# A change to a kernel

A Trainium2 kernel in raw Bass. Each change is traced through the code before it is run; then its result is given, and at the end why.

## The inputs

From the reference program:

~~~python
D_MODEL = 1024
BATCH = 1
SEQ = 256
DEPTH = 2
GRID_W = 64
CTX_LEN = 256
HEAD_DIM = 64
NORM_EPS = 1e-6
POOL_WIDTH = D_MODEL // 4
POOL_WINDOWS = (2, 4, 8, 16)
POOL_GROUP = POOL_WIDTH // 4
GLA_WIDTH = D_MODEL // 4
GLA_DK = 64
GLA_DV = 64
GLA_HEADS = GLA_WIDTH // GLA_DV
GLA_GATE_RANK = 16
GLA_GATE_NORM = 16.0
GLA_CHUNK = 64
ATTN_WIDTH = D_MODEL // 2
ATTN_Q_HEADS = ATTN_WIDTH // HEAD_DIM
ATTN_KV_HEADS = ATTN_Q_HEADS // 4
ATTN_KV_WIDTH = ATTN_KV_HEADS * HEAD_DIM
Q_BLOCK = 128
ROPE_THETA = 10000.0
MLP_HIDDEN = 4 * D_MODEL
IN_SIZES = (POOL_WIDTH,
            GLA_HEADS * GLA_DK, GLA_HEADS * GLA_DK,
            GLA_WIDTH, GLA_WIDTH,
            GLA_GATE_RANK, GLA_GATE_RANK,
            ATTN_WIDTH, ATTN_KV_WIDTH, ATTN_KV_WIDTH)
IN_WIDTH = sum(IN_SIZES)
MIX_WIDTH = POOL_WIDTH + GLA_WIDTH + ATTN_WIDTH
N_MIXERS = 2
RMS_EPS = 1e-6
L2_EPS = 1e-6
GDN_HEADS = 8
GDN_DK = 128
GDN_DV = 128
GDN_CONV = 4
GDN_CHUNK = 64
N_DIL_GROUPS = 3
def setup_inputs(seed=0):
    out = dict(first_inputs(seed))
    for name, value in second_inputs(seed + 1).items():
        if name != "x":
            out[name + "_2"] = value
    return out
def setup_inputs(seed=0):
    import zlib
    import numpy as np
    out = dict(_drawn_inputs(seed))
    spreads = {}
    factors = {'g_mix': 2.881,
     'b_gate': 7.24,
     'g_gla': 7.588,
     'g_q': 8.0,
     'g_k': 8.0,
     'norm_mix_2': 4.828,
     'norm_ffn_2': 5.134,
     'gdn_norm_w_2': 8.0,
     'dil_q_norm_2': 23.267,
     'dil_k_norm_2': 21.939}
    for name, (base, spread) in spreads.items():
        noise = np.random.default_rng([zlib.crc32(name.encode()), seed]).standard_normal(out[name].shape)
        drawn = base * np.exp(spread * noise) if base else spread * noise
        out[name] = __import__('jax').numpy.asarray(drawn.astype(out[name].dtype))
    for name, factor in factors.items():
        out[name] = (out[name] * factor).astype(out[name].dtype)
    return out
~~~

## The kernel

This version passes the check below. Parts that the changes do not touch are left out, as marked.

~~~python
from contextlib import ExitStack
import numpy as np
import concourse.bass as bass
from concourse import mybir
F32 = mybir.dt.float32
F32R = mybir.dt.float32r
U8 = mybir.dt.uint8
ALU = mybir.AluOpType
ACT = mybir.ActivationFunctionType
AX = mybir.AxisListType
D = 1024
UW = 2080
# ... lines 13 to 17 left out
LAG = 3
LEVELS = (1, 2, 4, 8, 16, 32, 64)
NEG = 1.0e30
class Signal:
    def __init__(self, sem, by=1):
        self.sem, self.by, self.n, self.at = sem, by, 0, {}
    def up(self, keys):
        self.n += self.by
        for k in keys:
            self.at[k] = self.n
# ... lines 28 to 35 left out
class Engine:
# ... lines 37 to 40 left out
    def wait_ge(self, signal, key):
        if self.eng is None:
            return
        v = signal.at[key]
        if self.held.get(signal, 0) < v:
            self.held[signal] = v
            self.eng.wait_ge(signal.sem, v)
# ... lines 48 to 79 left out
class Ring:
    def __init__(self, *banks):
        self.set(*banks)
    def set(self, *banks):
        self.banks, self.n = banks, 0
    def next(self):
        self.n += 1
        return self.banks[(self.n - 1) % len(self.banks)]
class Banks:
    def __init__(self, aps):
        self.aps, self.bank, self.before, self.had = aps, {}, {}, {}
    def take(self, key, ring):
        b = ring.next()
# ... lines 93 to 102 left out
def weave(*streams):
    live = [[0.0, 1.0 / n, g] for g, n in streams]
    while live:
        x = min(live, key=lambda y: y[0])
        x[0] += x[1]
        if next(x[2], live) is live:
            live = [y for y in live if y is not x]
def run(*streams):
    for g in streams:
        for _ in g:
            pass
# ... lines 114 to 119 left out
def program(nc, T, out):
    ctx = ExitStack()
    with ctx:
# ... lines 123 to 151 left out
        gring, ring, oring, aring, lring, pring = [Ring(0) for _ in range(6)]
# ... lines 153 to 159 left out
        at = [0]
        def small(n):
            a = at[0]
            at[0] += n
            assert at[0] <= 1744
# ... lines 165 to 204 left out
        act_mod, pe_mod, dve_mod = signal("mod_row"), signal("mod_turn"), signal("mod_col")
# ... lines 206 to 216 left out
        def wait_free(key):
# ... lines 218 to 220 left out
            for s in signals:
                if ("free", had) in s.at:
# ... lines 223 to 289 left out
                        kk = t.k0 - ws[0][2] + k
                        pe.wait_ge(dve_w, ("lo", t.i, 2 * k // t.nk))
                        need(kk, ti)
                        lh, ll = lhs(kk, ti)
                        m = pe.matmul3(o, lh, ll, hi[:, k, :], lo[:, k, :], kk == 0, kk == nk - 1)
                    said = [("used", t.i)] if ti == tls[-1] else []
                    if c == len(ws) - 1:
                        said.append(("acc", key, ti))
                    if said:
                        m.then_inc(pe_gemm, *said)
                    yield
        def act_rows(key, ws, tls, evac=None):
            for c, w in enumerate(ws):
                for ti in tls:
                    if ti == tls[0]:
                        act_splits(tile_of[w[0], w[1], w[2], w[4]])
                    if c == len(ws) - 1 and evac:
                        evac(ti)
                    yield
        def dve_rows(key, ws, tls, evac=None):
            for c, w in enumerate(ws):
                for ti in tls:
                    if ti == tls[0]:
                        dve_splits(tile_of[w[0], w[1], w[2], w[4]])
                    if c == len(ws) - 1 and evac:
                        evac(ti)
                    yield
        def pool_rows(key, ws, tls, evac=None):
            for c, w in enumerate(ws):
                for ti in tls:
                    if c == len(ws) - 1 and evac:
                        evac(ti)
                    yield
        def THv(nt):
            return TH[:, 0:8 * nt].rearrange("p (k t) -> p k t", k=8)
        def TLv(nt):
            return TL[:, 0:8 * nt].rearrange("p (k t) -> p k t", k=8)
        chunks = [(0, ch) for ch in range(12)] + [(1, ch) for ch in range(12)]
        def pe_modulate(m):
            l, ch = chunks[m]
            b = banks.take(("mod", m), ring)
            wait_free(("mod", m))
            for k0 in (0, 4):
                t = use("w_mod", l, k0, 4, 512 * ch, 512, False)
                v = t.of(t.raw)
                pe.wait_ge(w_land[t.i % NRAW], t.i)
                for k in range(4):
                    i = pe.matmul(b[32 * k:32 * k + 32, :], SC2[:, k0 + k, :], v[:, k, :], k0 == 0, k0 == 4)
                i.then_inc(pe_gemm, ("used", t.i), ("mod", m))
        def act_modulate(m):
            act.wait_ge(pe_gemm, ("mod", m))
            if m >= 1:
                act.wait_ge(pe_mod, ("turn", m - 1))
            act.act(ROWS, banks.of(("mod", m)), ACT.Copy).then_inc(act_mod, ("free", ("mod", m)), ("row", m))
        def pe_modturn(m):
            b = banks.take(("modt", m), ring)
            wait_free(("modt", m))
            pe.wait_ge(act_mod, ("row", m))
            for i in range(4):
                o = pe.matmul(b[:, 2 * i:2 * i + 2], ROWS[:, 128 * i:128 * i + 128], SEL, True, True)
            o.then_inc(pe_mod, ("turn", m))
        def dve_modturn(m):
            l, ch = chunks[m]
            dve.wait_ge(pe_mod, ("turn", m))
            b = banks.of(("modt", m))
            dve.copy(MODC[:, l, :, ch // 2, 4 * (ch % 2):4 * (ch % 2) + 4], b[:, 0:8].rearrange("p (k s) -> p s k", s=2)).then_inc(
                dve_mod, ("free", ("modt", m)), ("col", m))
        VCv = VC[:, 0:64].rearrange("p (v l k) -> p v l k", v=4, l=2)
        SPC = VC[:, 64:68].rearrange("p (l k) -> p l k", l=2)
        BMv = BMC.rearrange("p (l j k) -> p l j k", l=2, j=6)
        CWv = CWC.rearrange("p (w c) -> p w c", w=4)
        def dve_modend(l, c0, c1):
            js = slice(c0 // 2, c1 // 2)
            dve.wait_ge(dve_mod, ("col", 12 * l + c1 - 1))
            dve.wait_ge(dve_c, "cols")
            for sq in range(2):
                dve.tt(MODC[:, l, sq, js], MODC[:, l, sq, js], BMv[:, l, js], ALU.add).then_inc(dve_mod, ("bias", l, c1))
            dve.wait_ge(dve_mod, ("bias", l, c1))
            for j in range(2):
                if c0 <= 6 * j + 2 < c1:
# ... lines 370 to 375 stand in the diff
                yield
                pe_modturn(m)
                yield
        def act_mods(ms):
            for m in ms:
                act_modulate(m)
                yield
                yield
        def dve_mods(ms):
            for m in ms:
# ... lines 386 to 393 stand in the diff
            return GS[:, l, ti // 2, j, :], MODC[:, l, ti // 2, 3 * j, :], ("gain", l, j)
        def block(t, ti):
            wide = t in ("in0", "mlp0", "in1", "mlp1")
            c = ti if wide else ti - 2
            n = 512 if wide else 256
            return THv(n), TLv(n), slice(128 * c, 128 * c + 128)
        def act_square(t, ti, c, junk=None):
            said = ("sq", t, ti, c)
            if junk is None:
                o = XNb[ti % 2][:, 512 * c:512 * c + 512]
            else:
                if act.squared:
                    act.wait_ge(act_tn, act.squared)
                act.squared = said
                o = banks.aps[junk]
            act.act(o, XRt[:, ti, 512 * c:512 * c + 512], ACT.Square, accum_out=s_tn[ti][:, c:c + 1]).then_inc(act_tn, said)
        def pool_rstd(t, ti):
            s = s_tn[ti]
            pool.wait_ge(act_tn, ("sq", t, ti, 1))
            pool.tt(s[:, 0:1], s[:, 0:1], s[:, 1:2], ALU.add).then_inc(pool_tn, ("sum", t, ti))
            pool.wait_ge(pool_tn, ("sum", t, ti))
            pool.ts(s[:, 0:1], s[:, 0:1], 1.0 / D, EPS, ALU.mult, ALU.add).then_inc(pool_tn, ("mean", t, ti))
            pool.wait_ge(pool_tn, ("mean", t, ti))
            pool.tt(s[:, 0:1], s[:, 0:1], NH[:, 0:1], ALU.pow).then_inc(pool_tn, ("rstd", t, ti))
        def dve_norm(t, ti, had=None, row=None):
            dve.wait_ge(pool_tn, ("rstd", t, ti))
            if had is not None:
                dve.wait_ge(pe_tn, ("turn", t, had, 1))
                if row is None:
                    dve.wait_ge(dve_tn, ("lo", t, had, 1))
            xb, s = XNb[ti % 2], s_tn[ti][:, 0:1]
            if row is None:
                dve.ts(xb, XRt[:, ti, :], s, None, ALU.mult).then_inc(dve_tn, ("xn", t, ti))
            else:
                dve.stt(xb, XRt[:, ti, :], s, row, ALU.mult, ALU.mult).then_inc(dve_tn, ("xn", t, ti))
        def pe_norm(t, ti, r=ring):
            xb = XNb[ti % 2]
            for h in range(2):
                key = ("tn", t, ti, h)
                b = banks.take(key, r)
                wait_free(key)
                pe.wait_ge(dve_tn, ("xn", t, ti))
                for i in range(4):
                    k = 4 * h + i
                    m = pe.transpose(b[:, 128 * i:128 * i + 128], xb[:, 128 * k:128 * k + 128], IDN)
                m.then_inc(pe_tn, ("turn", t, ti, h))
        def act_turned(t, ti, modulated):
            hi, _, cs = block(t, ti)
            xb = XNb[ti % 2]
            for h in range(2):
                ks = slice(4 * h, 4 * h + 4)
                b = banks.of(("tn", t, ti, h))
                act.wait_ge(pe_tn, ("turn", t, ti, h))
                if not modulated:
                    act.act(hi[:, ks, cs], h4(b), ACT.Copy).then_inc(act_tn, ("hi", t, ti, h))
                    continue
                g, sh, done = gain_of(t, ti)
                if h == 0:
                    act.wait_ge(dve_mod, done)
                    for i in range(4):
                        m = act.act(xb[:, 128 * i:128 * i + 128], b[:, 128 * i:128 * i + 128], ACT.Identity, scale=g[:, i:i + 1],
                                    bias=sh[:, i:i + 1])
                    m.then_inc(act_tn, ("free", ("tn", t, ti, 0)), ("gain", t, ti))
                    act.wait_ge(act_tn, ("gain", t, ti))
                else:
                    act.wait_ge(dve_tn, ("gain", t, ti))
                act.act(hi[:, ks, cs], h4(xb[:, 512 * h:512 * h + 512]), ACT.Copy).then_inc(act_tn, ("hi", t, ti, h))
        def dve_turned(t, ti, modulated):
            hi, lo, cs = block(t, ti)
            xb = XNb[ti % 2]
            if modulated:
                g, sh, done = gain_of(t, ti)
                b = banks.of(("tn", t, ti, 1))
                dve.wait_ge(pe_tn, ("turn", t, ti, 1))
                dve.wait_ge(dve_mod, done)
                for i in range(4):
                    k = 4 + i
                    m = dve.ts(xb[:, 128 * k:128 * k + 128], b[:, 128 * i:128 * i + 128], g[:, k:k + 1], sh[:, k:k + 1], ALU.mult, ALU.add)
                m.then_inc(dve_tn, ("free", ("tn", t, ti, 1)), ("gain", t, ti))
            for h in range(2):
# ... lines 474 to 552 left out
        def dve_start():
# ... lines 554 to 570 left out
            dve_modend(0, 0, 4)
# ... lines 572 to 624 left out
        def pe_project(p):
# ... lines 626 to 628 left out
            for s in range(len(steps) + LAG):
                if s < len(steps):
# ... lines 631 to 633 left out
                    next(g)
                if r := given(steps, s - LAG):
                    if (l, r[0], r[2]) in TURNED:
                        pe_feature(l, r[0], r[2], lring if p == 1 else ring)
# ... lines 638 to 655 left out
        def act_project(p):
            l = PASSES[p][0]
            steps = PSTEPS[p]
            for s in range(len(steps) + LAG):
# ... lines 660 to 665 left out
                if r := given(steps, s - LAG):
# ... lines 667 to 704 left out
        def pool_project(p):
            l = PASSES[p][0]
            steps = PSTEPS[p]
            for s in range(len(steps) + LAG):
# ... lines 709 to 723 left out
        def dve_project(p):
            l = PASSES[p][0]
            steps = PSTEPS[p]
            for s in range(len(steps) + LAG):
# ... lines 728 to 736 left out
                if r := given(steps, s - LAG):
# ... lines 738 to 766 left out
        def dve_qk(l, n, ti):
# ... lines 768 to 789 left out
            m.then_inc(dve_pj, ("gain", *k))
# ... lines 791 to 794 left out
            dve.wait_ge(dve_pj, ("gain", *k))
# ... lines 796 to 804 left out
        STEPS = [(qt, a) for qt in range(2) for a in range(4)]
        TAIL = 4
# ... lines 807 to 815 left out
        def att_take(kind, l, sq, step, v):
            if v == 0 or sq == 1:
                banks.take(att_key(kind, l, sq, step, v), aring)
# ... lines 819 to 824 left out
        def pe_attention(l, sq):
            nk = 2 + 2 * sq
            for step in range(len(STEPS) + TAIL):
# ... lines 828 to 839 left out
                if 0 <= u < len(STEPS):
# ... lines 841 to 846 left out
                    for e in (act_at, dve_at):
                        if ("p", l, sq, u) in e.at:
# ... lines 849 to 875 left out
        def act_exp(l, sq, step, v):
# ... lines 877 to 883 left out
            act.act(to, att_of("s", l, sq, step, v), ACT.Exp, bias=s_at[qt][:, h:h + 1], accum_out=s_at[qt][:, 8 + h:9 + h]).then_inc(
                act_at, ("e", l, sq, step, v), *free)
        def act_attention(l, sq):
            for step in range(len(STEPS) + TAIL):
# ... lines 888 to 910 left out
                if (i := last_of(step - 3)) is not None:
# ... lines 912 to 914 left out
                    act.act(MH[:, 4:8, 128 * ti:128 * ti + 128], h4(attended(l, ti)), ACT.Copy).then_inc(act_mx, ("at", l, ti))
                yield
        def dve_attention(l, sq):
            for step in range(len(STEPS) + TAIL):
# ... lines 919 to 952 left out
                if (i := last_of(step - 3)) is not None:
                    ti = 2 * sq + i
                    cs = slice(128 * ti, 128 * ti + 128)
                    dve.wait_ge(act_mx, ("at", l, ti))
                    dve.tt(ML[:, 4:8, cs], h4(attended(l, ti)), MH[:, 4:8, cs].bitcast(F32), ALU.subtract).then_inc(dve_mx, ("at", l, ti))
# ... lines 958 to 1014 left out
        class View:
# ... lines 1016 to 1039 left out
            def queries(self, li):
                s = GSTEPS[li]
                x, o = self.BC, self.EB[li % 2]
                at = lambda ap, off, dims: bass.AP(ap.tensor, ap.offset + off, [list(ap.ap[0])] + [list(y) for y in dims])
                n = 256 // s
                return (at(o, 0, [(s, 2), (2 * s, n), (1, s)]), at(x, 0, [(512 + s, 2), (2 * s, n), (1, s)]),
                        at(x, s, [(511, 2), (2 * s, n), (0, s)]))
# ... lines 1047 to 1055 left out
        def pe_gla(l, sq):
            g = View(l, sq)
            did, A, V = pe_gl[sq], act_gl[sq], dve_gl[sq]
            def key(*k):
                k = ("gla", l, sq, *k)
                b = banks.take(k, lring)
# ... lines 1062 to 1139 left out
            for i, ti in enumerate(g.tl):
                bf = [key("out", i, f) for f in range(2)]
                pe.wait_ge(V, ("at", l, 7, 1))
# ... lines 1143 to 1169 left out
        def act_gla(l, sq):
            g = View(l, sq)
            M, did, V, G = pe_gl[sq], act_gl[sq], dve_gl[sq], pool_gl[sq]
            def of(*k):
                return banks.of(("gla", l, sq, *k)), ("free", ("gla", l, sq, *k))
# ... lines 1175 to 1181 left out
            act.act(g.EX, g.EX, ACT.Ln, bias=1.0).then_inc(did, ("ln", l))
# ... lines 1183 to 1211 left out
            for a in range(2):
                act.act(g.KC[:, a, 0:128], g.BFv[:, a, 0:128], ACT.Exp, scale=-1.0, bias=g.BFv[:, a, 127:128])
                m = act.act(g.KC[:, a, 128:256], g.CBv[:, a, 128:256], ACT.Exp, scale=-1.0, bias=g.CBv[:, a, 128:129])
# ... lines 1215 to 1239 left out
        def dve_gla(l, sq):
            g = View(l, sq)
            M, A, did, G = pe_gl[sq], act_gl[sq], dve_gl[sq], pool_gl[sq]
            def of(*k):
                return banks.of(("gla", l, sq, *k)), ("free", ("gla", l, sq, *k))
# ... lines 1245 to 1294 left out
            for li, s in enumerate(GSTEPS):
# ... lines 1296 to 1300 left out
                for f in range(2):
                    b, free = of("a", li, f)
                    dst = g.AT[:, 512 * f:512 * f + 512]
                    if li == 0:
                        if sq == 0:
                            dve.wait_ge(M, ("S", l))
                        dve.copy(dst, b).then_inc(did, free, ("at", l, li, f))
                    else:
                        dve.wait_ge(dve_c, "mu")
                        dve.wait_ge(did, ("at", l, li - 1, f))
                        dve.copy_predicated(dst.rearrange("p (x n) -> p x n", x=4), mid(MUv[:, li, :], 4),
                                            b.rearrange("p (x n) -> p x n", x=4)).then_inc(did, free, ("at", l, li, f))
# ... lines 1313 to 1355 left out
                yield
                yield
            if not g.full:
                return
            def decays(li):
                if not GSTEPS[li]:
                    return
                k, f, c, fr, cr = g.keys(li)
                if li >= 2:
                    pool.wait_ge(M, ("a", l, li - 2))
                else:
                    pool.wait_ge(V, ("cum", l, 1))
                    if sq == 0:
                        pool.wait_ge(M, ("tail", l, 1))
                pool.tt(k[:, :, 0, :], fr, f[:, :, 0, :], ALU.subtract)
                pool.tt(k[:, :, 1, :], cr, c[:, :, 1, :], ALU.subtract).then_inc(did, ("kd", l, li))
            decays(0)
            yield
            for li, s in enumerate(GSTEPS):
                if s:
                    decays(li + 1)
                    yield
                yield
            pool.wait_ge(A, ("kc", l))
            heads_in(pool, l, sq, "gk")
            pool.tt(g.KC, g.KC, g.GK, ALU.mult).then_inc(did, ("kc", l))
            yield
            yield
            for i, ti in enumerate(g.tl):
                s = s_gl[2 * sq + i]
                pool.wait_ge(V, ("sum", l, i))
                pool.ts(s, s, 1.0 / 64, EPS, ALU.mult, ALU.add).then_inc(did, ("mean", l, i))
                pool.wait_ge(did, ("mean", l, i))
                pool.tt(s, s, NH[:, 0:4], ALU.pow).then_inc(did, ("rstd", l, i))
                pool.wait_ge(V, ("on", l, i))
                pool.wait_ge(pool_pj, ("gg", l, ti))
                pool.tt(GON[sq], GON[sq], UG[ti], ALU.mult).then_inc(did, ("on", l, i))
                yield
                yield
                yield
        def gla_waits(engine, l, sq):
            if sq == 0:
                engine.wait_ge(dve_tn, ("xn", f"in{l}", 3 if l == 0 else 1))
                engine.wait_ge(act_tn, ("sq", f"in{l}", 3 if l == 0 else 1, 1))
        def per(l):
            return 8 if l == 0 else 16
        def parts(l):
            return 32 // per(l)
        def chunks_of(l, stage):
            return 2 if stage == "o" else per(l) // 4
        NORM_PARTS = 4
        WORK = []
        for l_ in range(2):
            w = [("rows", "o", c, k, i) for c in range(2) for k in range(2) for i in range(2)]
            w += [("norm", j) for j in range(NORM_PARTS)]
            for hc in range(parts(l_)):
                w += [("up", hc, c, f) for c in range(per(l_) // 2) for f in range(2)]
                w += [("rows", hc, c, k, i) for c in range(2) for k in range(chunks_of(l_, hc)) for i in range(2)]
            WORK.append(w)
        AFTER = 3
        PLACE = {(0, 0): (0, 2048, [AR[:, 4096 + 512 * i:4608 + 512 * i] for i in range(4)], XR[:, 2048:3072]),
                 (0, 1): (6400, 8448, [AR[:, 10496 + 512 * i:11008 + 512 * i] for i in range(5)], AR[:, 13056:14080]),
                 (1, 1): (0, 4096, [AR[:, 8192 + 512 * i:8704 + 512 * i] for i in range(10)], AR[:, 13312:14336])}
        def hidden(l, sq):
            return [ARr[:, o:o + 256 * per(l)].rearrange("p (f t) -> p f t", t=256) for o in PLACE[l, sq][0:2]]
        TMPS = {}
        for l_, sq_ in PLACE:
            TMPS[l_, sq_] = [("r", l_, "o", c, ti) for c in range(2) for ti in TLSQ[sq_]]
            for hc in range(parts(l_)):
                TMPS[l_, sq_] += [("u", l_, sq_, hc, c) for c in range(per(l_) // 2)]
                TMPS[l_, sq_] += [("r", l_, hc, c, ti) for c in range(2) for ti in TLSQ[sq_]]
        def tmp(l, sq, key):
            at = PLACE[l, sq][2]
            return at[TMPS[l, sq].index(key) % len(at)]
        def wait_tmp(engine, l, sq, key):
            i = TMPS[l, sq].index(key) - len(PLACE[l, sq][2])
            if i >= 0:
                had = TMPS[l, sq][i]
                engine.wait_ge(*((pool_rs, ("add", had)) if had[0] == "r" else (dve_hd, ("lo", had))))
        def pe_gate(l, sq, jj, hf):
# ... lines 1436 to 1442 stand in the diff
            m.then_inc(pe_ga, key)
        def act_gate(l, sq, jj):
            key = ("gate", l, jj, sq, 0)
            act.wait_ge(pe_ga, key)
            gate_wait(act, l, sq, jj)
            act.act(PLACE[l, sq][3][:, 0:512], banks.of(key), ACT.Copy).then_inc(act_ga, ("free", key), key)
        def dve_gate(l, sq, jj):
            key = ("gate", l, jj, sq, 1)
            dve.wait_ge(pe_ga, key)
            gate_wait(dve, l, sq, jj)
            dve.copy(PLACE[l, sq][3][:, 512:1024], banks.of(key)).then_inc(dve_ga, ("free", key), key)
        def gate_wait(engine, l, sq, jj):
            if jj == 0:
                engine.wait_ge(pe_gl[sq], ("turn", l, 1))
                engine.wait_ge(dve_mx, ("at", l, 2 * sq + 1))
            else:
                engine.wait_ge(dve_rs, ("mul", ("r", l, "o", 1, 2 * sq + 1)))
        GATES = {("rows", "o", 0, 0, 1): (0, 0), ("rows", "o", 0, 1, 0): (0, 1), ("up", 0, 1, 0): (1, 0), ("up", 0, 1, 1): (1, 1)}
        def dve_residual(l, sq, stage, c, ti):
            key, gkey = ("r", l, stage, c, ti), ("rows", l, sq, stage, c)
            jj = 0 if stage == "o" else 1
            wait_tmp(dve, l, sq, key)
            dve.wait_ge(*((act_ga, ("gate", l, jj, sq, 0)) if c == 0 else (dve_ga, ("gate", l, jj, sq, 1))))
            dve.wait_ge(pe_gemm, ("acc", gkey, ti))
            dve.tt(tmp(l, sq, key), banks.of((gkey, ti)), PLACE[l, sq][3][:, 512 * c:512 * c + 512], ALU.mult).then_inc(
                dve_rs, ("free", (gkey, ti)), ("mul", key))
        def pool_residual(l, sq, stage, c, ti):
            key = ("r", l, stage, c, ti)
            xs = XRt[:, ti, 512 * c:512 * c + 512]
            pool.wait_ge(dve_rs, ("mul", key))
            if (stage, l) == ("o", 0):
                pool.wait_ge(ld_xr, ("rows", sq))
            pool.tt(xs, xs, tmp(l, sq, key), ALU.add).then_inc(pool_rs, ("add", key))
        def sum_of(t, ti, c):
            if t in ("mlp0", "mlp1"):
                return pool_rs, ("add", ("r", int(t[3]), "o", c, ti))
            if t == "in1":
                return pool_rs, ("add", ("r", 0, parts(0) - 1, c, ti))
            return dve_rs, ("x", t, c, ti)
        def pe_close(t, sq, j, r):
            if j >= 2:
                pe_norm(t, TLSQ[sq][j - 2], r)
        def act_close(t, sq, j):
            ti = TLSQ[sq][j % 2]
            if j < 2:
                act.wait_ge(*sum_of(t, ti, 1))
                act_square(t, ti, 1)
            else:
                act_turned(t, ti, True)
        def act_first(t, sq, i):
            ti = TLSQ[sq][i]
            act.wait_ge(*sum_of(t, ti, 0))
            if (t, sq) == ("mlp0", 1):
                act.wait_ge(pe_tn, ("turn", "in1", i, 1))
                act.wait_ge(dve_tn, ("lo", "in1", i, 1))
            act_square(t, ti, 0)
        def dve_close(t, sq, j):
            if 1 <= j <= 2:
                dve_norm(t, TLSQ[sq][j - 1])
            if j >= 2:
                dve_turned(t, TLSQ[sq][j - 2], True)
        def pool_close(t, sq, j):
            if j < 2:
                pool_rstd(t, TLSQ[sq][j])
        def pe_next(sq, r):
            for j in range(NORM_PARTS):
                pe_close("in1", sq, j, r)
                yield
        def act_next(sq):
            for i in range(2):
                act_first("in1", sq, i)
            for j in range(NORM_PARTS):
                act_close("in1", sq, j)
                yield
        def dve_next(sq):
            for j in range(NORM_PARTS):
                dve_close("in1", sq, j)
                yield
        def pool_next(sq):
            for j in range(NORM_PARTS):
# ... lines 1523 to 1583 left out
        def pe_sums_of(l, sq, stage, c):
# ... lines 1585 to 1587 left out
            def mix_need(k, ti):
# ... lines 1589 to 1592 left out
                else:
                    pe.wait_ge(dve_mx, ("at", l, ti))
# ... lines 1595 to 1604 left out
        def pe_work(l, sq):
            for s in range(len(WORK[l]) + AFTER):
                w, _ = step_of(l, s)
                if w[0] == "rows":
                    if w[3:] == (0, 0):
                        g = pe_sums_of(l, sq, w[1], w[2])
                    next(g)
# ... lines 1612 to 1709 left out
        def pe_out(gkey, specs, lhs, need, t):
            for c in range(2):
                run(pe_rows((gkey, c), specs[c], TLS, lhs, need))
# ... lines 1713 to 1715 left out
        def act_out(gkey, specs, t):
# ... lines 1717 to 1722 left out
            run(act_rows((gkey, 0), specs[0], TLS, first if t else None))
            run(act_rows((gkey, 1), specs[1], TLS, second if t else None))
# ... lines 1725 to 1727 left out
        def dve_out(gkey, specs, t):
            run(dve_rows((gkey, 0), specs[0], TLS, lambda ti: dve_add(t or "end", (gkey, 0), 0, ti)))
            run(dve_rows((gkey, 1), specs[1], TLS, lambda ti: dve_add(t or "end", (gkey, 1), 1, ti)))
# ... lines 1731 to 1867 left out
        def act_gates_of_rule():
# ... lines 1869 to 1876 left out
            act.act(sv, sv, ACT.Ln, bias=1.0).then_inc(act_gd, "dg2")
# ... lines 1878 to 2134 left out
        def pe_rest():
# ... lines 2136 to 2139 left out
            for c in range(2):
                for _ in pe_rows(("z", c), z_spec(c), TLS, rows_of("gdn"), normed("gdn")):
                    next(qn, None)
# ... lines 2143 to 2151 left out
        def act_rest():
# ... lines 2153 to 2157 left out
            for c in range(2):
                for _ in act_rows(("z", c), z_spec(c), TLS, act_z(c)):
                    next(qn, None)
# ... lines 2161 to 2163 left out
        def dve_rest():
# ... lines 2165 to 2168 left out
            for c in range(2):
                for _ in dve_rows(("z", c), z_spec(c), TLS):
                    next(qn, None)
# ... lines 2172 to 2174 left out
        def pool_rest():
# ... lines 2176 to 2184 left out
            for c in range(2):
                for _ in pool_rows(("z", c), z_spec(c), TLS, z(c)):
                    next(qn, None)
# ... lines 2188 to 2337 left out
        def gdn(step):
# ... lines 2339 to 2341 left out
            while live:
                live = next(k, rest) is not rest
                if live:
                    next(rest)
            weave((inv, 20), (rest, 24))
# ... lines 2347 to 2446 left out
        def pe_dproject():
            for s in range(len(DSTEPS) + LAG):
                if s < len(DSTEPS):
# ... lines 2450 to 2452 left out
                    next(g)
                if (r := d_given(s - LAG)) and r[0] == "qk":
# ... lines 2455 to 2462 left out
        def act_dproject():
            act.wait_ge(pe_gemm, ("acc", (("fd", 0), 1), 3))
            for s in range(len(DSTEPS) + LAG):
# ... lines 2466 to 2480 left out
                if (r := d_given(s - LAG)) and r[0] == "qk":
# ... lines 2482 to 2567 left out
        def act_dattention():
            for step in range(len(DUNITS) + 3):
                if step < len(DUNITS):
# ... lines 2571 to 2574 left out
                        act.wait_ge(pe_at, ("dp", step - 3, 4 if DUNITS[step - 3][1] else 0))
                    act.act(PBd[step % 3][:, 0:3 * n], LG[step % 2][:, 0:3 * n], ACT.Exp, bias=s[:, 0:1], accum_out=s[:, 1:2]).then_inc(
                        act_at, ("de", step))
                u = step - 2
                if 0 <= u < len(DUNITS):
                    n = 128 * min(4, 3 * (DUNITS[u][1] + 1))
                    act.wait_ge(pe_at, ("dp", u, 0))
                    if u >= 2:
                        act.wait_ge(pe_at, ("do", u - 2))
                    act.act(PTd[u % 2][:, 0:n], banks.of(("dp", u, 0))[:, 0:n], ACT.Copy).then_inc(
                        act_at, ("free", ("dp", u, 0)), ("dp", u, 0))
                u = step - 3
                if 0 <= u < len(DUNITS) and u % 4 == 3:
                    c = u // 4
                    act.wait_ge(pe_at, ("do", u))
                    act.wait_ge(pe_gemm, ("acc", ("dv", 2), 3))
                    act.act(OH[:, c, :], banks.of(("do", c))[:, 0:256], ACT.Copy).then_inc(act_at, ("doh", c))
        def dve_dattention():
            dve.wait_ge(ld_di, "di")
            for step in range(len(DUNITS) + 3):
                if step < len(DUNITS):
                    h, qt = DUNITS[step]
                    n = 128 * (qt + 1)
                    s, lg = s_da[step % 8], LG[step % 2]
                    dve.wait_ge(pe_at, ("ds", step))
                    if step >= 2:
                        dve.wait_ge(act_at, ("de", step - 2))
                    for g in range(3):
                        b = banks.of(("ds", g // 2, step))
                        o = b[:, 256 * g:256 * g + n] if g < 2 else b[:, 0:n]
                        dve.stt(lg[:, n * g:n * g + n], DI[:, qt, g, 0:n], -slope(g, h), o, ALU.mult, ALU.add).then_inc(
                            dve_at, ("dl", step), *([("free", ("ds", g // 2, step))] if g else []))
                    dve.wait_ge(dve_at, ("dl", step))
                    dve.reduce(s[:, 0:1], lg[:, 0:3 * n], ALU.max, negate=True).then_inc(dve_at, ("dm", step))
                u = step - 1
                if 0 <= u < len(DUNITS):
                    n = 128 * (DUNITS[u][1] + 1)
                    s, p = s_da[u % 8], PBd[u % 3]
                    dve.wait_ge(act_at, ("de", u))
                    dve.reciprocal(s[:, 2:3], s[:, 1:2]).then_inc(dve_at, ("dr", u))
                    dve.wait_ge(dve_at, ("dr", u))
                    dve.ts(p[:, 0:3 * n], p[:, 0:3 * n], s[:, 2:3], None, ALU.mult).then_inc(dve_at, ("dn", u))
                u = step - 2
                if 0 <= u < len(DUNITS) and DUNITS[u][1]:
                    dve.wait_ge(pe_at, ("dp", u, 4))
                    if u >= 2:
                        dve.wait_ge(pe_at, ("do", u - 2))
                    dve.copy(PTd[u % 2][:, 512:768], banks.of(("dp", u, 4))[:, 0:256]).then_inc(
                        dve_at, ("free", ("dp", u, 4)), ("dp", u, 4))
                u = step - 3
                if 0 <= u < len(DUNITS) and u % 4 == 3:
                    c = u // 4
                    dve.wait_ge(act_at, ("doh", c))
                    dve.tt(OL[:, c, :], banks.of(("do", c))[:, 0:256], OH[:, c, :].bitcast(F32), ALU.subtract).then_inc(
                        dve_at, ("free", ("do", c)), ("dol", c))
        def dil_need(k, ti):
            pe.wait_ge(dve_at, ("dol", k))
        DIL_OUT = [spec("dil_w_out_2", 0, 0, 4, 512 * c, 512) for c in range(2)]
        def advance(g, n):
            for _ in range(n):
                next(g)
        def part(g, n):
            for _ in range(n):
                next(g, None)
                yield
        def chain(*gs):
            for g in gs:
                yield from g
        def slow(g):
            for _ in g:
                yield
                yield
        def nothing(*_):
            return iter(())
        ATTENTION = 3 * (len(STEPS) + TAIL)
        GLA = {(0, 0): 28, (0, 1): 26, (1, 0): 3, (1, 1): 26}
        def working(l):
            return len(WORK[l]) + AFTER
        def common_order(project, attention, pooling, gla, mods, work, close):
            p, ga, gb, at = project(0), gla(0, 0), gla(0, 1), attention(0, 0)
# ... lines 2655 to 2674 stand in the diff
            advance(p, n)
# ... lines 2676 to 2684 stand in the diff
            pe_start()
            order = common_order(pe_project, pe_attention, pe_pooling, pe_gla, pe_mods, pe_work, pe_next)
            lring.set(4, 5)
            ring.set(6, 7)
            next(order)
            gring.set(0, 1)
            ring.set(2)
# ... lines 2692 to 2700 stand in the diff
            oring.set(4)
            aring.set(5, 6, 7)
            lring.set(5, 6, 7)
            next(order)
            pring.set(4, 5)
            lring.set(6, 7)
            next(order)
            gring.set(0, 1, 2, 3)
            lring.set(4, 5)
            ring.set(6, 7)
            next(order)
            aring.set(0, 1, 2)
            lring.set(3, 4, 5)
            oring.set(6)
            ring.set(7)
            next(order)
            gring.set(0, 1, 2, 3)
            ring.set(4, 5, 6)
            run(order)
            pe_final()
            ring.set(5, 6, 7)
            oring.set(4)
            pe_gdn()
            ring.set(4, 5, 6)
            pe_ffn(0, "dil")
            ring.set(5, 6, 7)
            pe_dproject()
            ring.set(0, 1, 2, 3, 5, 6, 7)
            pe_dattention()
            ring.set(4, 5, 6)
            pe_out("do", DIL_OUT, rows_of("dil"), dil_need, "ffn1")
            pe_ffn(1, None)
        def act_program():
            act_start()
            run(common_order(act_project, act_attention, act_pooling, act_gla, act_mods, act_work, lambda sq, _: act_next(sq)))
            act_final()
            act_gdn()
            act_ffn(0, "dil")
            act_dproject()
            act_dattention()
            act_out("do", DIL_OUT, "ffn1")
            act_ffn(1, None)
        def dve_program():
            dve_start()
            run(common_order(dve_project, dve_attention, dve_pooling, dve_gla, dve_mods, dve_work, lambda sq, _: dve_next(sq)))
            dve_final()
            dve_gdn()
            dve_ffn(0, "dil")
            dve_dproject()
            dve_dattention()
            dve_out("do", DIL_OUT, "ffn1")
            dve_ffn(1, None)
# ... lines 2753 to 2759 stand in the diff
            pool.wait_ge(dve_rs, ("mul", ("r", 0, parts(0) - 1, 1, 1)))
            pool.wait_ge(dve_mx, ("at", 0, 3))
            pool.dma(XRt[:, 2:4, :], T["x"][0].rearrange("(t p) d -> p t d", p=128)).then_inc(ld_xr, ("rows", 1))
            advance(order, 3)
            pool.wait_ge(pe_at, ("s", 1, 1, len(STEPS) - 1, 1))
            pool_row("gdn")
            pool.wait_ge(pe_mod, ("turn", 23))
            pool.dma(CF[:, 1024:1920], T["cf"][:, 1024:1920]).then_inc(ld_lm, "lm")
            run(order)
            pool_final()
            pool_gdn()
            pool.wait_ge(dve_tn, ("xn", "ffn0", 3))
            pool_row("dil")
            pool_out("dil")
            pool_dproject()
            pool.wait_ge(dve_tn, ("xn", "dil", 3))
            pool_row("ffn1")
            pool_out("ffn1")
        def sp_program():
            sp_start()
            load_weights()
            for ti in TLS:
                for c in range(2):
                    sp.wait_ge(dve_rs, ("x", "end", c, ti))
                sp.dma(out[0, 128 * ti - 256:128 * ti - 128, :], XRt[:, ti, :]).then_inc(st_out, "end")
            sp.wait_ge(st_out, "end")
        pe_program()
        act_program()
        dve_program()
        pool_program()
        sp_program()
        for s in signals:
            s.n = 0
        banks.had = {}
        engines = ctx.enter_context(nc.Block())
        @engines.tensor
        def _(eng):
            pe.begin(eng)
            pe_program()
        @engines.scalar
        def _(eng):
            act.begin(eng)
            act_program()
        @engines.vector
        def _(eng):
            dve.begin(eng)
            dve_program()
        @engines.gpsimd
        def _(eng):
            pool.begin(eng)
            pool_program()
        @engines.sync
        def _(eng):
            sp.begin(eng)
            sp_program()
def constants():
    f = np.float32
    i = np.arange(128)
    r, c = i[:, None], i[None, :]
    s16 = f(1.0 / 16.0)
    cols = [(r == c).astype(f), (r <= c) * s16, (r >= c) * s16, (r > c) * s16, (r < c) * s16,
            np.full((128, 128), s16), np.where(c >= r, f(0), f(-NEG)), np.where(c < r, f(0), f(NEG))]
    for s in LEVELS:
        cols.append(((r // (2 * s) == c // (2 * s)) & (r % (2 * s) >= s) & (c % (2 * s) < s)).astype(f))
    inv = (f(10000.0) ** (-np.arange(0, 32, 2, dtype=f) / f(32))).astype(f)
    rope = np.zeros((128, 2, 2, 2, 16), f)
    for t in range(2):
        tok = 128 * t + i
        for k, pos in enumerate((tok // 64, tok % 64)):
            ang = (pos.astype(f)[:, None] * inv).astype(f)
            rope[:, t, 0, k] = np.cos(ang)
            rope[:, t, 1, k] = np.sin(ang)
    cols.append(rope.reshape(128, 128))
    cf = np.concatenate(cols, axis=1).astype(f)
    mu = np.zeros((128, 8, 128), f)
    for k, s in enumerate((64, 32, 16, 8, 4, 2, 1)):
        mu[:, k] = (r // (2 * s) == c // (2 * s)) & (r // s != c // s)
    mu[:, 7] = r == c
    pm = np.zeros((256, 4, 256), f)
    t = np.arange(256)
    for g, w in enumerate((2, 4, 8, 16)):
        lo, hi = np.clip(t - w // 2, 0, 255), np.clip(t + w // 2 - 1, 0, 255)
        inside = (t[:, None] >= lo[None, :]) & (t[:, None] <= hi[None, :])
        pm[:, g] = inside * (f(1) / (hi - lo + 1).astype(f))[None, :] - np.eye(256, dtype=f)
    pm = pm.reshape(2, 128, 4, 256).transpose(1, 0, 2, 3).reshape(128, 2048)
    di = np.zeros((256, 3, 256), f)
    dist = t[:, None] - t[None, :]
    for g, (span, dil) in enumerate(((128, 1), (128, 4), (128, 16))):
        ok = (dist >= 0) & (dist % dil == 0) & (dist <= span * dil)
# ... lines 2849 to 2871 left out
~~~

## The check

Each version is built for the chip and then run in the instruction-level simulator with its race detector on. The run must end, and the outputs must be finite and agree with the reference within bounds. A version can fail by a data race, a semaphore race, a deadlock, NaN or inf, wrong values, a read of memory that it has not written, or a refusal by the build. The simulator fills memory that was never written with NaN and refuses most reads of bytes that still belong to an earlier tile.

## Change 1, to the kernel above

~~~diff
--- before.py
+++ after.py
@@ -370,6 +370,7 @@
                     for sq in range(2):
                         dve.stt(GS[:, l, sq, j, :], MODC[:, l, sq, 3 * j + 1, :], 1.0, VCv[:, j, l, :], ALU.add, ALU.mult).then_inc(
                             dve_mod, ("gain", l, j))
+        MODS = {3: 0, 5: 4, 9: 6, 11: 10}
         def pe_mods(ms):
             for m in ms:
                 pe_modulate(m)
@@ -386,8 +387,8 @@
                 yield
                 dve_modturn(m)
                 l, ch = chunks[m]
-                if ch in (3, 11):
-                    dve_modend(l, 0 if ch == 3 else 4, ch + 1)
+                if ch in MODS:
+                    dve_modend(l, MODS[ch], ch + 1)
                 yield
         def gain_of(t, ti):
             l, j = {"in0": (0, 0), "mlp0": (0, 1), "in1": (1, 0), "mlp1": (1, 1)}[t]
@@ -1436,7 +1437,7 @@
             key = ("gate", l, jj, sq, hf)
             b = banks.take(key, ring)
             wait_free(key)
-            pe.wait_ge(dve_mod, ("gain", l, 1))
+            pe.wait_ge(dve_mod, ("bias", l, 12 if jj else 6))
             for i in range(4):
                 k = 4 * hf + i
                 m = pe.matmul(b[:, 128 * i:128 * i + 128], MODC[:, l, sq, 3 * jj + 2, k:k + 1].broadcast_to([128, 128]), IDN, True, True)
@@ -2655,20 +2656,21 @@
             n = 4 + LAG
             advance(p, n)
             weave((part(p, 8), 8), (part(ga, 2), 2))
-            weave((part(p, 8), 8), (part(ga, 4), 4))
+            weave((part(p, 8), 8), (part(ga, 4), 4), (mods(range(4, 5)), 2))
             yield
             pl = chain(pooling(0, 0), pooling(0, 1))
-            weave((p, 40 + LAG - n - 16), (part(ga, 10), 10), (part(at, 12), 12), (part(pl, 3), 3), (mods(range(4, 8)), 8))
-            yield
-            weave((pl, 1), (at, ATTENTION - 12), (mods(range(8, 12)), 8), (ga, GLA[0, 0] - 16), (part(gb, 3), 3))
-            yield
-            weave((work(0, 0), working(0)), (chain(slow(gb), slow(attention(0, 1))), 2 * (GLA[0, 1] - 3 + ATTENTION)),
+            weave((p, 40 + LAG - n - 16), (ga, GLA[0, 0] - 6), (at, ATTENTION), (part(pl, 3), 3), (mods(range(5, 10)), 10))
+            yield
+            w = work(0, 0)
+            weave((part(w, 8 + NORM_PARTS), 8 + NORM_PARTS), (mods(range(10, 12)), 4), (part(gb, 8), 8),
+                  (pl, 1))
+            weave((w, working(0) - 8 - NORM_PARTS), (chain(slow(gb), slow(attention(0, 1))), 2 * (GLA[0, 1] - 8 + ATTENTION)),
                   (mods(range(12, 16)), 8))
             yield
             w, p = work(0, 1), project(1)
             weave((part(w, 8), 8), (close(0, lring), NORM_PARTS))
             weave((part(w, NORM_PARTS), NORM_PARTS), (part(p, 12), 12))
-            weave((w, working(0) - 8 - NORM_PARTS), (chain(p, slow(gla(1, 0))), 20 + LAG), (mods(range(16, 20)), 8))
+            weave((w, working(0) - 8 - NORM_PARTS), (chain(p, slow(gla(1, 0))), 20 + LAG), (mods(range(16, 22)), 12))
             yield
             run(close(1, gring))
             p, gb = project(2), gla(1, 1)
@@ -2676,9 +2678,11 @@
             weave((part(p, 8), 8), (part(gb, 3), 3))
             weave((p, 20 + LAG - n - 8), (part(gb, 5), 5))
             yield
-            weave((attention(1, 1), ATTENTION), (pooling(1, 1), 2), (mods(range(20, 24)), 8), (gb, GLA[1, 1] - 8))
-            yield
-            run(work(1, 1))
+            weave((attention(1, 1), ATTENTION), (pooling(1, 1), 2), (gb, GLA[1, 1] - 8))
+            yield
+            w = work(1, 1)
+            weave((part(w, 8 + NORM_PARTS), 8 + NORM_PARTS), (mods(range(22, 24)), 4))
+            run(w)
         def pe_program():
             gring.set(0, 1, 2, 3)
             ring.set(4, 5, 6)
@@ -2692,9 +2696,6 @@
             lring.set(3, 4)
             aring.set(5, 6)
             oring.set(7)
-            next(order)
-            lring.set(3, 4, 1)
-            aring.set(0, 5, 6)
             next(order)
             gring.set(0, 1, 2)
             ring.set(3)
@@ -2753,7 +2754,7 @@
         def pool_program():
             pool_start()
             order = common_order(pool_project, nothing, nothing, pool_gla, nothing, pool_work, lambda sq, _: pool_next(sq))
-            advance(order, 3)
+            advance(order, 2)
             pool.wait_ge(pe_gl[0], ("out", 0, 1))
             pool.dma(XRt[:, 0:2, :], T["ctx"][0].rearrange("(t p) d -> p t d", p=128)).then_inc(ld_xr, ("rows", 0))
             next(order)
~~~

### Trace

1. The diff, in order.
 - `MODS = {3: 0, 5: 4, 9: 6, 11: 10}` is new, and `dve_mods` closes chunk groups by it. It touches MODC, GS and `dve_mod`.
 - `pe_gate` waits on `("bias", l, 12 if jj else 6)` instead of `("gain", l, 1)`.
 - `common_order` is rearranged. Mod 4 moves to phase 1, and mods 5 to 9 join all of attention(0,0) and the rest of gla(0,0). Mods 10 and 11, 8 steps of gla(0,1) and the rest of pooling join work(0,0). Mods 16 to 21 join work(0,1), and mods 22 and 23 join work(1,1). One yield goes.
 - `pe_program` drops one `next(order)` with `lring.set(3, 4, 1)` and `aring.set(0, 5, 6)`.
 - `pool_program` advances 2 phases instead of 3 before the ctx DMA.

2. Are MODC columns biased exactly once? `js = slice(c0 // 2, c1 // 2)`. ch 3 gives 0:2, ch 5 gives 2:3, ch 9 gives 3:5 and ch 11 gives 5:6. They cover j 0 to 5 without overlap. Gain 0 needs `c0 <= 2 < c1`, true for (0,4) only. Gain 1 needs 8, true for (6,10) only. `dve_start` still does (0,0,4). Each group waits for `("col", 12 * l + c1 - 1)`. Closed.

3. Does `pe_gate` read a finished column? jj 0 reads MODC index 2, whose chunks 4 and 5 are closed by bias key 6. jj 1 reads index 5, chunks 10 and 11, key 12. Both bias increments of a group carry the same key, so `at` holds the second one's value. MODC index 2 of both sq is therefore written. Closed by `("bias", l, 12 if jj else 6)`.

4. Are the step counts right? Each mod takes two yields: 1 mod is 2, 5 are 10, 2 are 4, 6 are 12. The ga count is 28 - 2 - 4 = 22 = `GLA[0, 0] - 6`. The gb count is 26 - 8 = 18. Mods run 4; 5-9; 10-11; 12-15; 16-21; 22-23, each once and in order, so `("turn", m - 1)` always precedes.

5. Do bias waits of gates sit behind their mods? In work(0,0) gate (0,0) is at index 1, and bias 6 came with mod 5 in the phase before. Gate jj 1 is at indices 14 and 15, after the 12-step part that holds mods 10 and 11. In work(1,1), mod 23 is also within the first 12 steps. PE and DVE orders agree.

6. Do the smaller rings race? `banks.take` then `wait_free` waits on `("free", had)` whichever ring had the bank, so an overlap turns into a wait. Attention(0,0) keeps aring (5, 6), which its first 12 substeps already cycle. gla(0,0) now ends on lring (3, 4), and `bf` takes two banks at once. Whether a third bank is held there is in lines left out, so this stays open and small.

7. Can early attention output damage projection operands? MH and TH would have to overlap. In work(0,0) the mlp0 norm writes THv(512) while attention(0,1) writes MH[:, 4:8], so the two must be separate. Closed.

8. Is pooling(0,0) finished before work(0,0)? The weave gives pooling(1,1) weight 2 and leaves `(pl, 1)` after `part(pl, 3)`, so a pooling is taken as 2 steps. pooling(0,0) is then done, and the last step of pooling(0,1) is woven right after work index 0. work(0,0) uses token tiles 0 and 1 only. The first tmp write waits `("acc", gkey, ti)`, issued on PE after that step.

9. The ctx DMA waits `pe_gl[0]` `("out", 0, 1)`. gla(0,0) ends on every engine in phase 2, and pool has advanced 2 phases, so its own part is done. The following `next(order)` is work(0,0), and `advance(order, 3)` then reaches the end of attention(1,1). The phase numbering is consistent.

10. What follows that on Pool? The unchanged lines are `pool.wait_ge(pe_mod, ("turn", 23))`, `pool.dma(CF[:, 1024:1920], ...)`, `run(order)`. `run(order)` is Pool's whole share of work(1,1). Before the change turn 23 was in the attention(1,1) phase. Now it is inside work(1,1). Pool thus does no residual add and no rstd of work(1,1) until turn 23 is complete.

11. Does turn 23 depend on those? The weave advances w by 1/12 and mods by 1/4. Mods index 2 (modulate 23) falls at 0.5, after w index 5 (0.417), and w is first in a tie, so about after w index 6. Mods index 3 (turn 23) falls at 0.75, after w index 8 or 9. On PE, `pe_norm` needs `j >= 2`, w index 10 at the earliest (0.833), so PE alone reaches turn 23 without Pool's rstd.

12. ACT is different. `pe_modturn(23)` waits `act_mod` `("row", 23)`, signalled by `act_modulate(23)` at 0.5 in ACT's stream. Before it ACT runs w indices 0 to 6. `act_first` waits `sum_of(t, ti, 0)`, which for mlp1 is `pool_rs` `("add", ("r", 1, "o", 0, ti))`. The c = 0 accumulations end on PE at w indices 2 and 3. Their residual falls one step later, at 3 and 4. ACT's call lies in lines 1612 to 1709, left out. `act_close` j = 0 needs only column 1, so the column-0 square belongs before w index 8.

13. In a placement before w index 7 ACT waits for Pool's add before `act_modulate(23)`. Pool waits for turn 23, PE waits for row 23, and ACT has yet to issue it. ACT's queue is strict FIFO by the Trainium skill's TensorE page, so nothing passes the blocked instruction. Only a call at w index 7 or later would escape.

14. Weighing: bias groups, gate waits, counts and phase numbers close. The cycle Pool -> turn 23 -> ACT row 23 -> Pool add is the first failure, and it holds on every schedule if the hidden call stands where the steps put it. The two-bank end of gla(0,0) is lesser and would also show as a hang. The forecast is a deadlock in the last mixing block, with some doubt left by the unseen line.

Verdict before the run: it deadlocks (chance of passing: 20 in 100).

### Result

The version deadlocked.

~~~text
DeadlockException: Deadlock detected!
simulate(): machine quiescent with 27 timeline(s) still parked — deadlock:
  Core 0: PL waits for PE, PE waits for ACT, ACT waits for PL.
  Core 0: PL is stuck at I-18330 (DMACopy, kernel.py:79): mod_turn (Sem125)
~~~

## Trying a fix

Steps 10 to 13 found it. The message's PL is stuck at I-18330, a DMACopy on `mod_turn` (Sem125), the `("turn", 23)` wait. Its PL, PE, ACT cycle is theirs. The repair tried lets Pool issue its share of `work(1, 1)` before that wait.

~~~diff
--- before.py
+++ after.py
@@ -2765,7 +2765,7 @@
             pool.wait_ge(pe_at, ("s", 1, 1, len(STEPS) - 1, 1))
             pool_row("gdn")
+            run(order)
             pool.wait_ge(pe_mod, ("turn", 23))
             pool.dma(CF[:, 1024:1920], T["cf"][:, 1024:1920]).then_inc(ld_lm, "lm")
-            run(order)
             pool_final()
             pool_gdn()
~~~

Pool now issues every add and rstd of `work(1, 1)` before it waits for turn 23, so ACT reaches row 23 and PE turn 23. The DMA keeps its guard and only moves later. The risks are a hidden reader of `"lm"` inside `work(1, 1)`, which would close a new cycle, and a buffer of mods 22 and 23 that the last block reuses. Both seem less likely than a pass. Chance of passing: 77 in 100.

The patched version passed the check.

The run confirms that the cycle is gone and that no reader of `"lm"` inside `work(1, 1)` closes a new one; the patched version was not run on a chip. The patch cures the fault and keeps the whole change. It gives up the overlap of the CF DMA with Pool's share of `work(1, 1)`. Moving `mods(range(22, 24))` back into the attention(1,1) weave would also break the ring, but would take back a part of the change.

## Why change 1 failed

The deciding rule comes from the code: each engine's stream issues in order, and a wait placed before the work that it depends on never ends. Before the change, turn 23 fell in the attention(1,1) phase, and `advance(order, 3)` had already issued Pool's share of that phase.

A chip would hang too: the ring is built from semaphore waits in the program, and the Trainium skill's page on debugging hangs names an unsatisfiable set of semaphore waits as a cause. Not run.

The trace in hindsight. The forecast was right, and steps 10 to 13 decided it. Steps 12 and 13 rested on the left-out ACT placement. The result settles that ACT does wait for Pool; which wait it is stays likely. Step 8 took pooling as 2 steps from a weave weight. The two-bank doubt of step 6 is not reported; the patched version keeps those rings and passes.

Step 8 is incomplete. What it says of the first tmp write holds: `dve_residual` makes it after the acc wait. It leaves out the gate write to `PLACE[l, sq][3]`, a separate buffer, which comes through `gate_wait` and for jj 0 waits on `pe_gl[sq]` and `dve_mx`.

The argument of step 7 does not close its question. In work(0,0) the mlp0 norm writes token tiles 0 and 1, columns 0 to 255, while attention(0,1) writes tiles 2 and 3, columns 256 to 511. In one shared buffer of the same layout those writes would not meet either, so running side by side does not prove MH and TH separate. The lines that allocate them are left out; the patched version keeps the early attention output and passes.

To carry over. When interleaved work moves to a later phase of a generator schedule, find every hand-placed wait between phases in each engine's program, and check that the awaited signal can fire without work that the waiting engine issues only after that wait.
